# A change to a kernel

A Trainium2 kernel in raw Bass for eight cores. Each change is traced through the code before it is run; then its result is given, and at the end why.

## The inputs

From the reference program:

~~~python
D_MODEL = 2048
BATCH = 4
SEQ = 2048
DEPTH = 1
DEC_BATCH = 128
DEC_SEQ = 4
PAST_LEN = 16384
PAGE_SIZE = 128
CHUNK = 128
HEAD_DIM_A = 128
D_A = D_MODEL
H_A = D_A // HEAD_DIM_A
D_B = D_MODEL
K_CONV = 31
D_FF = 5632
EPS = 1e-6
SPLITS = (D_A, 2 * D_A, 2 * D_A + D_B, 2 * D_A + 2 * D_B, 2 * D_A + 2 * D_B + D_MODEL)
D_IN = 2 * D_A + 2 * D_B + 2 * D_MODEL
kernel_name = "hybrid_gmlp_conformer_conv_decode_step"
def setup_inputs(seed: int = 0) -> dict:
    key = jax.random.key(seed)
    ks = jax.random.split(key, 24)
    f32 = jnp.float32
    def nrm(k, shape, scale):
        return jax.random.normal(k, shape, f32) * scale
    def gain(k, shape):
        return 1.0 + 0.02 * jax.random.normal(k, shape, f32)
    L = DEPTH
    return {
        "x_prompt": nrm(ks[0], (BATCH, SEQ, D_MODEL), 1.0),
        "x_sample": nrm(ks[1], (DEC_BATCH, DEC_SEQ, D_MODEL), 1.0),
        "cache_conv": nrm(ks[2], (L, DEC_BATCH, K_CONV - 1, D_B), 0.5),
        "ffn1_norm": gain(ks[3], (L, D_MODEL)),
        "ffn1_w_gu": nrm(ks[4], (L, D_MODEL, 2 * D_FF), D_MODEL ** -0.5),
        "ffn1_w_down": nrm(ks[5], (L, D_FF, D_MODEL), D_FF ** -0.5),
        "mix_norm": gain(ks[6], (L, D_MODEL)),
        "w_in": nrm(ks[7], (L, D_MODEL, D_IN), D_MODEL ** -0.5),
        "w_s": nrm(ks[8], (L, H_A, CHUNK, CHUNK), CHUNK ** -0.5),
        "b_s": gain(ks[9], (L, H_A, CHUNK)),
        "ln_v_g": gain(ks[10], (L, D_A)),
        "ln_v_b": nrm(ks[11], (L, D_A), 0.02),
        "w_pa": nrm(ks[12], (L, D_A, D_MODEL), D_A ** -0.5),
        "w_dw": nrm(ks[13], (L, K_CONV, D_B), K_CONV ** -0.5),
        "b_dw": nrm(ks[14], (L, D_B), 0.02),
        "ln_c_g": gain(ks[15], (L, D_B)),
        "ln_c_b": nrm(ks[16], (L, D_B), 0.02),
        "w_pb": nrm(ks[17], (L, D_B, D_MODEL), D_B ** -0.5),
        "w_out": nrm(ks[18], (L, D_MODEL, D_MODEL), D_MODEL ** -0.5),
        "ffn2_norm": gain(ks[19], (L, D_MODEL)),
        "ffn2_w_gu": nrm(ks[20], (L, D_MODEL, 2 * D_FF), D_MODEL ** -0.5),
        "ffn2_w_down": nrm(ks[21], (L, D_FF, D_MODEL), D_FF ** -0.5),
        "final_norm": gain(ks[22], (D_MODEL,)),
    }
~~~

## The kernel

This version passes the check below. Parts that the changes do not touch are left out, as marked.

~~~python
import numpy as np
import concourse.bass as bass
import concourse.mybir as mybir
from concourse.bass_utils import run_bass_kernel_spmd
F32 = mybir.dt.float32
BF16 = mybir.dt.bfloat16
AF = mybir.ActivationFunctionType
ALU = mybir.AluOpType
D = 2048
KC = 16
DFF = 5632
NT = 1118
NB = 1088
EPS = 1e-6
ENGS = ["pe", "act", "dve", "pool", "sp"]
SEG_A = [(0, 364), (364, 364), (728, 390)]
SEG_B = [(0, 364), (364, 364), (728, 360)]
XOFF = [0, 23296, 46592]
PV_F1, PV_MIX, PV_F2, PV_FIN, PV_LCG, PV_LCB, PV_LVG, PV_LVB = range(8)
PV_BDW = 8 * 16
NPV = 8 * 16 + 64
NSLOT = 4
SLOT_B = 8192
SKEW = 3
OFF_PV = 0
OFF_ONES = OFF_PV + NPV * 4
OFF_EPS = OFF_ONES + 256
OFF_WST = OFF_EPS + 16
OFF_MS = OFF_WST + 4096
OFF_MSKC = OFF_MS + 2048
OFF_VST = OFF_MSKC + 64
OFF_MV = OFF_VST + 1728
OFF_RS = OFF_MV + 80
OFF_NM = OFF_RS + 48
OFF_SLOTS = 9280
assert OFF_NM + 48 <= OFF_SLOTS
OFF_A = OFF_SLOTS + NSLOT * SLOT_B
OFF_V = OFF_A
OFF_US = OFF_A + 36864
OFF_B = OFF_A + 71680
OFF_T = OFF_B + 71552
T_BYTES = 27520
ARENA_B = OFF_T + T_BYTES
class Plan:
    def __init__(self):
        self.q = {e: [] for e in ENGS}
        self.n = {e: 0 for e in ENGS}
        self.waited = {e: {} for e in ENGS}
        self.dcnt = {}
        self.needed = {e: set() for e in ENGS}
    def wait(self, eng, ev):
        if ev is None:
            return
        k, v = ev
        if self.waited[eng].get(k, 0) >= v:
            return
        self.waited[eng][k] = v
        if k in self.needed:
            self.needed[k].add(v)
        self.q[eng].append(("wait", k, v))
    def op(self, eng, fn, deps=()):
        for d in deps:
            self.wait(eng, d)
        self.n[eng] += 1
        self.q[eng].append(("op", fn, self.n[eng]))
        return (eng, self.n[eng])
    def dma(self, eng, out, in_, semkey, deps=()):
        for d in deps:
            self.wait(eng, d)
        c = self.dcnt.get(semkey, 0) + 16
        self.dcnt[semkey] = c
        self.q[eng].append(("dma", out, in_, semkey))
        return (semkey, c)
    def last(self, eng):
        return (eng, self.n[eng]) if self.n[eng] > 0 else None
class Ring:
    def __init__(self, items):
        self.items = items
        self.i = 0
        self.free = [[] for _ in items]
    def get(self):
        idx = self.i % len(self.items)
        self.i += 1
        return idx, self.items[idx], list(self.free[idx])
    def release(self, idx, events):
        self.free[idx] = [e for e in events if e is not None]
def build_program():
    nc = bass.Bass("TRN2", target_bir_lowering=False)
    def din(name, shape):
        return nc.dram_tensor(name, shape, F32, kind="ExternalInput").ap()
    def dout(name, shape):
        return nc.dram_tensor(name, shape, F32, kind="ExternalOutput").ap()
# ... lines 93 to 120 left out
    xsp = [nc.dram_tensor("xsp%d" % s, [128, KC, SEG_A[s][1]], F32, kind="Internal").ap() for s in range(3)]
    gd = nc.dram_tensor("gd", [KC, 128, 4, 280], BF16, kind="Internal").ap()
    cd = nc.dram_tensor("cd", [KC, 128, 4, 272], BF16, kind="Internal").ap()
    P = Plan()
    with nc.sbuf_tensor("arena", [128, ARENA_B // 4], F32) as arena, \
            nc.psum_tensor("ps", [128, 8, 512], F32) as ps:
        def view(off, shape, dt=F32):
            esz = 4 if dt == F32 else 2
            n = int(np.prod(shape))
            a = arena[:, off // 4:(off + n * esz) // 4]
            if dt != F32:
                a = a.bitcast(dt)
            if len(shape) == 2:
                a = a.rearrange("p (a b) -> p a b", a=shape[0])
            elif len(shape) == 3:
                a = a.rearrange("p (a b c) -> p a b c", a=shape[0], b=shape[1])
            return a
        PV = view(OFF_PV, [NPV])
        ONES = view(OFF_ONES, [128], BF16)
        EPSV = view(OFF_EPS, [4])
        WST = view(OFF_WST, [16, 128], BF16)
        MS = view(OFF_MS, [16, 64], BF16)
        MSKC = view(OFF_MSKC, [32], BF16)
        WP = view(OFF_T + 19840, [KC, 144], BF16)
        VST = view(OFF_VST, [9, 48])
        MV = view(OFF_MV, [9, 2])
        RS = view(OFF_RS, [9])
        NM = view(OFF_NM, [9])
        slots = [view(OFF_SLOTS + i * SLOT_B, [4096], BF16) for i in range(NSLOT)]
        X1 = [view(OFF_A + XOFF[s], [KC, SEG_A[s][1]]) for s in range(3)]
        X2 = [view(OFF_B + XOFF[s], [KC, SEG_B[s][1]]) for s in range(3)]
        H = view(OFF_B, [KC, NT], BF16)
        HID1 = view(OFF_B + 35776, [11, NT], BF16)
        CN = view(OFF_B + 35776, [KC, NB], BF16)
        H2 = view(OFF_US, [KC, NB], BF16)
        HID2 = view(OFF_A, [11, NB], BF16)
        V = view(OFF_V, [9, D], BF16)
        MM_ = view(OFF_V, [KC, NB], BF16)
        US = view(OFF_US, [KC, NB], BF16)
        RSTD = view(OFF_T, [1120])
        SQR = Ring([view(OFF_T + 4480 + i * 784, [392], BF16) for i in range(4)])
        TMPS = Ring([view(OFF_T + 7616 + i * 1568, [392]) for i in range(3)])
        banks = Ring([ps[:, b, :] for b in range(6)])
        stat_banks = Ring([ps[:, b, :] for b in (6, 7)])
        wring = Ring(slots)
        def mm(out, lhsT, rhs, start, stop, deps=()):
            return P.op("pe", lambda e: e.matmul(out, lhsT, rhs, start=start, stop=stop), deps)
        def act(out, in_, func, deps=(), **kw):
            return P.op("act", lambda e: e.activation(out=out, in_=in_, func=func, **kw), deps)
        def tt(out, in0, in1, op, deps=()):
            return P.op("dve", lambda e: e.tensor_tensor(out=out, in0=in0, in1=in1, op=op), deps)
        def ts(out, in0, s1, s2, op0, op1, deps=()):
            return P.op("dve", lambda e: e.tensor_scalar(out=out, in0=in0, scalar1=s1, scalar2=s2,
                                                         op0=op0, op1=op1), deps)
        def stt(out, in0, scalar, in1, op0, op1, deps=()):
            return P.op("dve", lambda e: e.scalar_tensor_tensor(out=out, in0=in0, scalar=scalar, in1=in1,
                                                                op0=op0, op1=op1), deps)
        def recip(out, in_, deps=()):
            return P.op("dve", lambda e: e.reciprocal(out=out, in_=in_), deps)
        def memset(out, val, deps=()):
            return P.op("dve", lambda e: e.memset(out, val), deps)
        def pvc(g, k):
            return PV[:, g * 16 + k:g * 16 + k + 1]
        wseq = []
# ... lines 185 to 195 left out
        wahead = []
        def wissue(after=()):
            if wseq:
                src, n = wseq.pop(0)
                idx, slot, free = wring.get()
                wahead.append((idx, slot, P.dma("pool", slot[:, 0:n], src, "w%d" % idx, deps=free + list(after))))
        def wnext():
            return wahead.pop(0)
        def wdone(idx, events):
            wring.release(idx, events)
            wissue()
        def wk(slot):
            return slot[:, 0:4096].rearrange("p (k n) -> p k n", n=256)
        e_ones = memset(ONES, 1.0)
        e_eps = memset(EPSV, EPS)
        e_mv = memset(MV, 1.0)
        x_ev = {}
        def load_tokens(s, after=()):
            for g in range(4):
                x_ev[(s, g)] = P.dma("sp", X1[s][:, 4 * g:4 * g + 4, :], xin[s][:, 4 * g:4 * g + 4, :],
                                     "x%d_%d" % (s, g), deps=after)
        load_tokens(0)
        ev_pv = P.dma("sp", PV, pv_d, "c_pv")
        def rms_steps(gidx, Xs, Hout, segs, s, xdep, out):
            x0, n = segs[s]
            st = {}
            def square(k):
                si, sq, sfree = SQR.get()
                ea = act(sq[:, 0:n], Xs[s][:, k, 0:n], AF.Square, deps=[xdep(s, k)] + sfree)
                st[k] = (si, sq, ea)
            def step(k):
                def run():
                    if k == 0:
                        bi, bk, bfree = stat_banks.get()
                        st["bank"] = (bi, bk)
                        for q in range(3):
                            square(q)
                    else:
                        bfree = []
                    if k + 3 < KC:
                        square(k + 3)
                    si, sq, ea = st[k]
                    bi, bk = st["bank"]
                    lm = mm(bk[:, 0:n], ONES, sq[:, 0:n], k == 0, k == KC - 1, deps=[ea, e_ones] + bfree)
                    SQR.release(si, [lm])
                    st["mm"] = lm
                return run
            def finish():
                bi, bk = st["bank"]
                ea = act(RSTD[:, x0:x0 + n], bk[:, 0:n], AF.Sqrt, deps=[st["mm"], e_eps], bias=EPSV[:, 0:1],
                         scale=1.0 / D)
                stat_banks.release(bi, [ea])
                er = recip(RSTD[:, x0:x0 + n], RSTD[:, x0:x0 + n], deps=[ea])
                for k in range(KC):
                    o = Hout[:, k, x0:x0 + n] if Hout is not None else Xs[s][:, k, 0:n]
                    out[(s, k)] = stt(o, Xs[s][:, k, 0:n], pvc(gidx, k), RSTD[:, x0:x0 + n], ALU.mult, ALU.mult,
                                      deps=[er, ev_pv])
            return [step(k) for k in range(KC)] + [finish]
        def run_steps(steps, n):
            for _ in range(min(n, len(steps))):
                steps.pop(0)()
        def ffn(segs, Hv, HID, Xs, hready, seg_steps, tail_steps, dn_seg, x_final, hook, first_order):
            hid = {}
            hid_free = {0: None, 1: None, 2: None}
            def unit(slot, lev, jj, s, steps):
                x0, n = segs[s]
                W = wk(slot)
                gi_, bg, gfree = banks.get()
                ui_, bu, ufree = banks.get()
                lg = lu = None
                for k in range(KC):
                    lg = mm(bg[:, 0:n], W[:, k, 0:128], Hv[:, k, x0:x0 + n], k == 0, k == KC - 1,
                            deps=[lev, hready[(s, k)]] + (gfree if k == 0 else []))
                ti, tmp, tfree = TMPS.get()
                ea = act(tmp[:, 0:n], bg[:, 0:n], AF.Silu, deps=[lg] + tfree)
                banks.release(gi_, [ea])
                run_steps(steps, 3)
                for k in range(KC):
                    lu = mm(bu[:, 0:n], W[:, k, 128:256], Hv[:, k, x0:x0 + n], k == 0, k == KC - 1,
                            deps=(ufree if k == 0 else []))
                ed = tt(HID[:, jj, x0:x0 + n], tmp[:, 0:n], bu[:, 0:n], ALU.mult, deps=[ea, lu, hid_free[s]])
                banks.release(ui_, [ed])
                TMPS.release(ti, [ed])
                hid[s] = ed
                run_steps(steps, 3)
                return lu
            def down(W, m, mi, s, lev):
                x0, n = segs[s]
                bi, bk, bfree = banks.get()
                ld = None
                for jj in range(11):
                    ld = mm(bk[:, 0:n], W[:, jj, mi * 128:(mi + 1) * 128], HID[:, jj, x0:x0 + n], jj == 0, jj == 10,
                            deps=[lev, hid[s]] + (bfree if jj == 0 else []))
                ed = stt(Xs[s][:, m, 0:n], bk[:, 0:n], 0.5, Xs[s][:, m, 0:n], ALU.mult, ALU.add, deps=[ld])
                banks.release(bi, [ed])
                hid_free[s] = ld
                return ld, ed
            for gi in range(4):
                if gi == 0:
                    held = []
                    for jj in range(SKEW):
                        if not wahead:
                            wissue(hook("w", jj))
                        held.append(wnext())
                        hook("wl", jj, held[jj][2])
                    if not wahead:
                        wissue()
                    for (s, jj) in first_order:
                        wi, slot, lev = held[jj]
                        if (s, jj) == (1, 0):
                            run_steps(seg_steps.get(1, []), 99)
                        if (s, jj) == (2, 0):
                            run_steps(seg_steps.get(2, []), 99)
                        nxt = 1 if (s, jj) in first_order[:first_order.index((1, 0))] else 2
                        lu = unit(slot, lev, jj, s, seg_steps.get(nxt, []) if s < 2 else [])
                        if s == 2:
                            wdone(wi, [lu])
                for jj in range(SKEW if gi == 0 else 0, 11):
                    wi, slot, lev = wnext()
                    lu = None
                    for s in range(3):
                        lu = unit(slot, lev, jj, s, [])
                    wdone(wi, [lu])
                nm = 8 if gi < 3 else 8 - dn_seg
                for mp in range(nm):
                    wi, slot, lev = wnext()
                    W = slot[:, 0:2816].rearrange("p (j n) -> p j n", n=256)
                    ld = None
                    for mi in range(2):
                        for s in range(3):
                            ld, ed = down(W, mp * 2 + mi, mi, s, lev)
                            if gi == 3:
                                x_final[(s, mp * 2 + mi)] = ed
                    wdone(wi, [ld])
                hook("g", gi)
                if gi == 3:
                    held = []
                    for mp in range(nm, 8):
                        held.append((mp,) + wnext())
                    for s in range(3):
                        for (mp, wi, slot, lev) in held:
                            W = slot[:, 0:2816].rearrange("p (j n) -> p j n", n=256)
                            for mi in range(2):
                                ld, ed = down(W, mp * 2 + mi, mi, s, lev)
                                x_final[(s, mp * 2 + mi)] = ed
                                if s > 0:
                                    run_steps(tail_steps[s - 1], 3)
                            if s == 2:
                                wdone(wi, [ld])
                        if s > 0:
                            run_steps(tail_steps[s - 1], 99)
                        hook("s", s)
        h1 = {}
        steps1 = {s: rms_steps(PV_F1, X1, H, SEG_A, s, lambda s_, k: x_ev[(s_, k // 4)], h1) for s in range(3)}
        x1f = {}
        hm = {}
        stepsm = {s: rms_steps(PV_MIX, X1, H, SEG_A, s, lambda s_, k: x1f[(s_, k)], hm) for s in range(3)}
        sp_ev = {}
        DN_SEG = 3
        cst = {}
        def hook1(what, i, ev=None):
            if what == "w":
                return [] if i == 0 else [x_ev[(i - 1, 3)]]
            if what == "wl" and i < 2:
                load_tokens(i + 1, [ev])
            if what == "g" and i == 0:
                o = OFF_T + 12320
                WSTT = view(o, [16, 128])
                MT = view(o + 8192, [128])
                MSK = view(o + 8704, [64])
                WCOL = view(o + 8960, [16, 4])
                g_ev = P.last("pe")
                c_ev = None
                for dst, src in ((MT, maskt_d), (MSK[0:94], masks_d), (WCOL[0:94], wcol_d),
                                 (WSTT, wst_d)):
                    c_ev = P.dma("sp", dst, src, "c1", deps=[g_ev])
                cst["ev"] = c_ev
                cst["v"] = (WSTT, MT, MSK, WCOL)
                P.dma("sp", csso_o, cache[:, 4:30, :], "o_csso")
            if what == "g" and i == 1:
                WSTT, MT, MSK, WCOL = cst["v"]
                tt(WST, WSTT, MT.unsqueeze(1).to_broadcast([128, 16, 128]), ALU.mult, deps=[cst["ev"]])
                cst["done"] = tt(MS[0:94].rearrange("p h (i s) -> p h i s", s=16),
                                 WCOL[0:94].unsqueeze(3).to_broadcast([94, 16, 4, 16]),
                                 MSK[0:94].rearrange("p (i s) -> p i s", s=16).unsqueeze(1)
                                 .to_broadcast([94, 16, 4, 16]), ALU.mult)
            if what == "g" and i == 2:
                P.dma("pool", MSKC, mskc_d, "c_wp", deps=[cst["done"]])
                cst["wp"] = P.dma("pool", WP, wp_d, "c_wp")
            if what == "g" and i == 3:
                m1 = 16 - 2 * DN_SEG
                for s in range(3):
                    sp_ev[(s, 0)] = P.dma("sp", xsp[s][:, 0:m1, :], X1[s][:, 0:m1, :], "xsa%d" % s,
                                          deps=[x1f[(s, m1 - 1)]])
            if what == "s":
                m1 = 16 - 2 * DN_SEG
                sp_ev[(i, 1)] = P.dma("sp", xsp[i][:, m1:16, :], X1[i][:, m1:16, :], "xsb%d" % i,
                                      deps=[x1f[(i, 15)]])
            return []
        run_steps(steps1[0], 99)
        ffn(SEG_A, H, HID1, X1, h1, {1: steps1[1], 2: steps1[2]}, stepsm, DN_SEG, x1f, hook1,
            [(0, 0), (0, 1), (1, 0), (1, 1), (0, 2), (1, 2), (2, 0), (2, 1), (2, 2)])
        o = OFF_US
        WD = []
        for _i in range(2):
            WD.append(view(o, [4, 9, 128], BF16)); o += 9216
        CNPR = Ring([view(o + i * 2176, [4, 272], BF16) for i in range(2)]); o += 4352
        GS = [view(o + i * 1024, [4, 8, 16], BF16) for i in range(3)]; o += 3072
        GPB = [view(o + i * 2240, [4, 280], BF16) for i in range(3)]; o += 6720
        assert o <= OFF_US + 34816
        TSR = Ring([view(OFF_T + 7616 + i * 1568, [392]) for i in range(3)])
        GP = [view(OFF_T + 12320 + i * 2240, [4, 280], BF16) for i in range(3)]
        GTF = [view(OFF_T + 19040 + i * 376, [94]) for i in range(2)]
# ... lines 409 to 418 left out
        gw = {}
        cn_ev = {}
        x1_dead = []
        def glu_unit(c, slot, lev, s, steps):
            x0, n = SEG_A[s]
            W = wk(slot)
            bbi, bb, bbfree = banks.get()
            ai, ba, afree = banks.get()
            lb = la = None
            for k in range(KC):
                lb = mm(bb[:, 0:n], W[:, k, 128:256], H[:, k, x0:x0 + n], k == 0, k == KC - 1,
                        deps=[lev, hm[(s, k)]] + (bbfree if k == 0 else []))
            ti, tsg, tfree = TSR.get()
            ea = act(tsg[:, 0:n], bb[:, 0:n], AF.Sigmoid, deps=[lb] + tfree)
            banks.release(bbi, [ea])
            run_steps(steps, 3)
            for k in range(KC):
                la = mm(ba[:, 0:n], W[:, k, 0:128], H[:, k, x0:x0 + n], k == 0, k == KC - 1,
                        deps=(afree if k == 0 else []))
            G = GP[c % 3]
            np_ = n if s < 2 else 296
            q0 = 8 + x0 // 4
            eg = tt(G[:, :, q0:q0 + np_ // 4], tsg[:, 0:np_].rearrange("p (q r) -> p r q", r=4),
                    ba[:, 0:np_].rearrange("p (q r) -> p r q", r=4), ALU.mult, deps=[ea, la] + gp_free[c % 3])
            if s == 2:
                tt(G[:, :, 264:280], tsg[:, 296:360].rearrange("p (r s) -> p r s", s=16),
                   ba[:, 296:360].rearrange("p (r s) -> p r s", s=16), ALU.mult)
                tt(G[:, 2:4, 0:1], tsg[:, 360:362].rearrange("p (r s) -> p r s", s=1),
                   ba[:, 360:362].rearrange("p (r s) -> p r s", s=1), ALU.mult)
                tt(G[:, :, 1:8], tsg[:, 362:390].rearrange("p (q r) -> p r q", r=4),
                   ba[:, 362:390].rearrange("p (q r) -> p r q", r=4), ALU.mult)
                eg = tt(GTF[c % 2], tsg[:, 266:360], ba[:, 266:360], ALU.mult, deps=gtf_free[c % 2])
                gl[c] = eg
            banks.release(ai, [eg])
            TSR.release(ti, [eg])
            run_steps(steps, 3)
            return la
        def glu_out(c):
            ev = P.dma("sp", gd[c], GP[c % 3], "gw%d" % (c % 3), deps=[gl[c]])
            gp_free[c % 3] = [ev]
            od = P.dma("sp", cst_o[:, c, :], GTF[c % 2], "o_cst%d" % (c % 2))
            gtf_free[c % 2] = [od]
            gw[c] = ev
        def glu_in():
            c = len(sh)
            if c not in gw or (c >= 3 and c - 3 not in cn_ev):
                return
            r = None
            for j in range(4):
                r = P.dma("sp", GPB[c % 3][32 * j:32 * j + 32], gd[c].rearrange("(g c) j n -> j c g n", g=4)[j],
                          "gr%d" % (c % 3), deps=[gw[c]] + gpb_free[c % 3] + x1_dead)
            sh[c] = r
        def conv_weights(c):
            wp = WP[:, c]
            e = None
            for h in range(2):
                e = tt(WD[c % 2][:, 2 * h:2 * h + 2].rearrange("p g b (i c) -> p (g b i) c", c=32),
                       MSKC.unsqueeze(1).to_broadcast([128, 72, 32]),
                       wp[:, 72 * h:72 * h + 72].unsqueeze(2).to_broadcast([128, 72, 32]), ALU.mult,
                       deps=[cst["wp"]] + wd_free[c % 2] + x1_dead)
            return e
        def conv_cache(c):
            return P.dma("pool", GS[c % 3], cachep[:, c].rearrange("p g (q s) -> p g q s", s=16), "gs%d" % (c % 3),
                         deps=gs_free[c % 3] + x1_dead)
# ... lines 483 to 511 left out
        for s in range(3):
            for c in range(SKEW):
                wi, slot, lev = held[c]
                la = glu_unit(c, slot, lev, s, stepsm[2])
                if s == 2:
                    wdone(wi, [la])
                    if c == 0:
                        x1_dead = [hm[(0, 15)], hm[(1, 15)], hm[(2, 15)]] + list(sp_ev.values())
                    glu_out(c)
                    glu_in()
            if s == 0:
                run_steps(stepsm[2], 99)
        for c in range(3):
            cg[c] = conv_cache(c)
        cw[0] = conv_weights(0)
        cw[1] = conv_weights(1)
        order = {3: [0], 4: [1, 2], 5: [3, 4]}
        for c in range(SKEW, KC):
            wi, slot, lev = wnext()
            la = None
            for s in range(3):
                la = glu_unit(c, slot, lev, s, [])
            wdone(wi, [la])
            glu_out(c)
            glu_in()
# ... lines 537 to 544 left out
        MEAN = view(OFF_T, [NB])
        RSC = view(OFF_T + 4352, [NB])
        SQC = Ring([view(OFF_T + 8704 + i * 768, [384], BF16) for i in range(6)])
        TBR = Ring([view(OFF_US + i * 4352, [NB]) for i in range(8)])
        TBR.free = [[wd_free[0][0], wd_free[1][0]] + [cn_ev[c] for c in range(KC)] for _ in range(8)]
        BSB = view(OFF_T + 19328, [D])
        bs_ev = P.dma("sp", BSB, bsr_d.to_broadcast([128, D]), "bs", deps=gp_free[0] + gp_free[1] + gp_free[2]
                      + gtf_free[0] + gtf_free[1] + [cw[KC - 1]])
        def rowsum(q):
            def run():
                rbi, rbk, rbfree = banks.get()
                erw = mm(rbk[:, 0:512], ONES, WST[:, 4 * q:4 * q + 4, :].rearrange("p a b -> p (a b)"), True, True,
                         deps=rbfree + [cst["done"]])
                for hh in range(4):
                    h = 4 * q + hh
                    e = stt(BSB[:, h * 128:(h + 1) * 128], rbk[:, hh * 128:(hh + 1) * 128], pvc(PV_LVB, h),
                            BSB[:, h * 128:(h + 1) * 128], ALU.mult, ALU.add, deps=[erw, bs_ev])
                banks.release(rbi, [e])
            return run
        t_dead = [gl[KC - 1], hm[(2, 15)]]
        lnst = {}
        def ln_square(s, k):
            x0, n = SEG_B[s]
            si, sq, sfree = SQC.get()
            ea = act(sq[:, 0:n], CN[:, k, x0:x0 + n], AF.Square, deps=[cn_ev[k]] + t_dead + sfree)
            lnst[(s, k)] = (si, sq, ea)
# ... lines 571 to 596 left out
        def ln_root():
            e4 = act(RSC, RSC, AF.Sqrt, deps=[lnst["e3"], e_eps], bias=EPSV[:, 0:1], scale=1.0)
            lnst["e5"] = recip(RSC, RSC, deps=[e4])
        def nothing():
            pass
        pend = []
        cn_fin = {}
        def ln_apply(k):
            def run():
                ti, tb, tfree = TBR.get()
                e6 = tt(tb, CN[:, k, :], MEAN, ALU.subtract, deps=[lnst["e5"]] + tfree)
                e7 = tt(tb, tb, RSC, ALU.mult, deps=[e6])
                pend.append((k, ti, tb, e7))
            return run
        def ln_silu(ks):
            def run():
                for (kk, tj, tbb, e) in [p_ for p_ in pend if p_[0] in ks]:
                    act(CN[:, kk, 0:1024].rearrange("p (q r) -> p r q", r=4),
                        tbb.rearrange("p (r n) -> p r n", n=272)[:, :, 0:256], AF.Silu, deps=[e],
                        scale=pvc(PV_LCG, kk), bias=pvc(PV_LCB, kk))
                    e9 = act(CN[:, kk, 1024:1088].rearrange("p (r s) -> p r s", s=16),
                             tbb.rearrange("p (r n) -> p r n", n=272)[:, :, 256:272], AF.Silu, deps=[e],
                             scale=pvc(PV_LCG, kk), bias=pvc(PV_LCB, kk))
                    TBR.release(tj, [e9])
                    cn_fin[kk] = e9
            return run
# ... lines 623 to 634 left out
        def v_stat(t, rows, nb, eg):
            e = P.op("dve", lambda e, t=t, rows=rows, nb=nb: e.bn_stats(
                out=VST[0:rows, t, nb * 6:nb * 6 + 6], in_=V[0:rows, t, nb * 256:(nb + 1) * 256]), deps=[eg])
            if nb == 7:
                st_ev[t] = P.op("dve", lambda e, t=t, rows=rows: e.bn_aggr(out=MV[0:rows, t, :],
                                                                           in_=VST[0:rows, t, :]),
                                deps=[e, e_mv])
        for nb in range(8):
            wi, slot, lev = wnext()
            W = wk(slot)
            lm = None
            for (t, rows, hc) in vt:
# ... lines 647 to 650 left out
                eg = act(V[0:rows, t, nb * 256:(nb + 1) * 256], bk[0:rows, 0:256], AF.Gelu_apprx_tanh,
                         deps=[lm] + v_wait)
                banks.release(bi, [eg])
                v_stats.append((t, rows, nb, eg))
# ... lines 655 to 670 left out
        VT = [view(OFF_US + 6272 + i * 8192, [D]) for i in range(2)]
        LNG = view(OFF_US + 6272 + 16384, [D])
        LNB = [view(OFF_US + 6272 + 24576, [992]), view(OFF_T + 12800, [1056])]
# ... lines 674 to 683 left out
        def v_out(vtile, rows, out, e_in, key):
            e1 = tt(vtile[0:rows], vtile[0:rows], LNG[0:rows], ALU.mult, deps=[e_in, ln_ev])
            tt(vtile[0:rows, 0:992], vtile[0:rows, 0:992], LNB[0][0:rows], ALU.add, deps=[e1])
            e2 = tt(vtile[0:rows, 992:2048], vtile[0:rows, 992:2048], LNB[1][0:rows], ALU.add, deps=[e1])
            return P.dma("sp", out, vtile[0:rows], key, deps=[e2])
# ... lines 689 to 695 left out
        us_after = []
        def u_unit(c, W, ci, s, lev):
            x0, n = SEG_B[s]
            bi, bk, bfree = banks.get()
            lm = None
            for k in range(KC):
                lm = mm(bk[:, 0:n], W[:, k, ci * 128:(ci + 1) * 128], H[:, k, x0:x0 + n], k == 0, k == KC - 1,
                        deps=[lev] + (bfree if k == 0 else []))
            u_ev[c] = act(U32[c % 2][:, x0:x0 + n], bk[:, 0:n], AF.Gelu_apprx_tanh, deps=[lm] + u_free[c % 2])
            banks.release(bi, [u_ev[c]])
            return lm
# ... lines 707 to 734 left out
        for cp_ in range(8):
            wi, slot, lev = wnext()
            W = wk(slot)
# ... lines 738 to 751 left out
        SAR = Ring([view(OFF_T + i * 1472, [364]) for i in range(2)])
        SBR = Ring([view(OFF_T + 2944 + i * 1472, [364]) for i in range(2)])
        TAR = Ring([(view(OFF_T + 5888 + i * 2944, [364]), view(OFF_T + 7360 + i * 2944, [364])) for i in range(2)])
# ... lines 755 to 796 left out
        for mg in range(4):
            for s in range(3):
                rl[(s, mg)] = P.dma("sp", X2[s][:, 4 * mg:4 * mg + 4, :],
                                    xsp[s][:, 4 * mg:4 * mg + 4, 0:SEG_B[s][1]], "xr%d_%d" % (s, mg),
                                    deps=[lya, lyb, lgb, sp_ev[(s, 0)], sp_ev[(s, 1)]])
        x2f = {}
        h2 = {}
        steps2 = {s: rms_steps(PV_F2, X2, H2, SEG_B, s, lambda s_, k: x2f[(s_, k)], h2) for s in range(3)}
        def out_unit(W, mi, m, s, lev):
            x0, n = SEG_B[s]
            bi, bk, bfree = banks.get()
            lm = None
            for k in range(KC):
                lm = mm(bk[:, 0:n], W[:, k, mi * 128:(mi + 1) * 128], MM_[:, k, x0:x0 + n], k == 0, k == KC - 1,
                        deps=[lev, m_ev] + (bfree if k == 0 else []))
            x2f[(s, m)] = tt(X2[s][:, m, :], bk[:, 0:n], X2[s][:, m, :], ALU.add, deps=[lm, rl[(s, m // 4)]])
            banks.release(bi, [x2f[(s, m)]])
            return lm
        OUT_SEG = 3
        for mp in range(8 - OUT_SEG):
            wi, slot, lev = wnext()
            lm = None
            for mi in range(2):
                for s in range(3):
                    lm = out_unit(wk(slot), mi, mp * 2 + mi, s, lev)
            wdone(wi, [lm])
        held = [(mp,) + wnext() for mp in range(8 - OUT_SEG, 8)]
        for s in range(3):
            for (mp, wi, slot, lev) in held:
                for mi in range(2):
                    lm = out_unit(wk(slot), mi, mp * 2 + mi, s, lev)
                    if s > 0:
                        run_steps(steps2[s - 1], 3)
                if s == 2:
                    wdone(wi, [lm])
            if s > 0:
                run_steps(steps2[s - 1], 99)
        x3f = {}
        yf = {}
        stepsf = {s: rms_steps(PV_FIN, X2, None, SEG_B, s, lambda s_, k: x3f[(s_, k)], yf) for s in range(3)}
        def hook2(what, i, ev=None):
            return []
        ffn(SEG_B, H2, HID2, X2, h2, {1: steps2[2]}, stepsf, 3, x3f, hook2,
            [(s, jj) for s in range(3) for jj in range(SKEW)])
        run_steps(stepsf[2], 99)
        for s in range(3):
            x0, n = SEG_B[s]
            for g in range(4):
                P.dma("sp", y_o[:, 4 * g:4 * g + 4, x0:x0 + n], X2[s][:, 4 * g:4 * g + 4, :], "o_y",
# ... lines 846 to 850 left out
        with contextlib.ExitStack() as stack:
            esem = {e: stack.enter_context(nc.semaphore("s_" + e)) for e in ("pe", "act", "dve", "pool")}
            dsem = {k: stack.enter_context(nc.semaphore("d_" + k)) for k in dkeys}
# ... lines 854 to 875 left out
            def _(e):
                emit("pe", e)
            @block.scalar
            def _(e):
                emit("act", e)
            @block.vector
            def _(e):
                emit("dve", e)
            @block.gpsimd
            def _(e):
                emit("pool", e)
            @block.sync
            def _(e):
                emit("sp", e)
    return nc
_CACHE = {}
def _consts():
    jj = np.arange(128)
    maskt = (jj[:, None] <= jj[None, :]).astype(np.float32)
    p = np.arange(64)
    pj, ps_ = p // 16, p % 16
    masks = np.zeros((94, 64), np.float32)
    masks[0:64] = ((ps_[:, None] == ps_[None, :]) & (pj[:, None] <= pj[None, :])).astype(np.float32)
    mskc = np.tile(np.eye(32, dtype=np.float32), (4, 1))
    return maskt, masks, mskc
def _pack_cols(ws, tiles):
    out = np.empty((len(tiles), 128, 4096), np.float32)
    for t, ranges in enumerate(tiles):
        blk = np.concatenate([ws[a][:, c0:c0 + n] for (a, c0, n) in ranges], axis=1)
        out[t] = blk.reshape(16, 128, 256).transpose(1, 0, 2).reshape(128, 4096)
    return out
def _pack_down(w):
    out = np.empty((32, 128, 2816), np.float32)
    for g in range(4):
        for mp in range(8):
            blk = w[g * 1408:(g + 1) * 1408, mp * 256:(mp + 1) * 256]
            out[g * 8 + mp] = blk.reshape(11, 128, 256).transpose(1, 0, 2).reshape(128, 2816)
    return out
def _pack_taps(wd):
    wp = np.zeros((4, 32, KC, 4, 9, 4), np.float32)
    w = wd.reshape(31, KC, 4, 32)
    for j in range(4):
        for b in range(9):
            for i in range(4):
                k = 4 * b + j - i - 2
                if 0 <= k <= 30:
                    wp[j, :, :, :, b, i] = w[k].transpose(2, 0, 1)
    return wp.reshape(128, KC, 144)
def _pack_cache(cc):
    out = np.zeros((4, 32, KC, 4, 8, 16), np.float32)
    c = cc.reshape(16, 30, KC, 4, 32)
    for j in range(4):
        for q in range(8):
            rr = 4 * q + j - 2
            if rr >= 0:
                out[j, :, :, :, q, :] = c[:, rr].transpose(3, 1, 2, 0)
    return out.reshape(128, KC, 4, 128)
def kernel(x_prompt, x_sample, cache_conv, ffn1_norm, ffn1_w_gu, ffn1_w_down, mix_norm,
# ... lines 934 to 936 left out
    A = lambda a: np.ascontiguousarray(np.asarray(a, dtype=f32))
# ... lines 938 to 946 left out
    pv[:, PV_BDW:] = np.tile(A(b_dw[0]).reshape(64, 32).T, (4, 1))
# ... lines 948 to 969 left out
        b, hf = c // 2, c % 2
# ... lines 971 to 977 left out
        for s, (x0, n) in enumerate(SEG_A):
# ... lines 979 to 984 left out
    R = res.results
# ... lines 986 to 992 left out
        b, hf = c // 2, c % 2
# ... lines 994 to 1006 left out
~~~

## The check

Each version is built for the chip and then run in the instruction-level simulator with its race detector on. The run must end, and the outputs must be finite and agree with the reference within bounds. A version can fail by a data race, a semaphore race, a deadlock, NaN or inf, wrong values, a read of memory that it has not written, or a refusal by the build. The simulator fills memory that was never written with NaN and refuses most reads of bytes that still belong to an earlier tile. The race detector takes semaphore waits and drains, with what follows from them, as order. Queue order serves between TensorE's matmuls and transposes, except in the row-tile case below; on another engine it does not order a compute instruction's write after an earlier compute instruction's read, whatever the distance. It also counts as data races, when nothing orders them, two engines on one PSUM bank and 32-partition quadrant, reads included; two matmuls from different row tiles of one tiling mode into one bank and quadrant; and two Pool instructions in which different Q7 cores both read or both write the same 16 partitions, the cores being counted from each operand's start partition. A wait on an engine's compute instruction covers its earlier compute instructions. Most reads of SBUF or PSUM bytes last written under another tensor's name are refused, padding included.

## Change 1, to the kernel above

~~~diff
--- before.py
+++ after.py
@@ -160,6 +160,7 @@
         RSTD = view(OFF_T, [1120])
         SQR = Ring([view(OFF_T + 4480 + i * 784, [392], BF16) for i in range(4)])
         TMPS = Ring([view(OFF_T + 7616 + i * 1568, [392]) for i in range(3)])
+        ACC = [view(OFF_T + 12320, [392]), view(OFF_T + 13888, [392]), view(OFF_T + 24448, [392])]
         banks = Ring([ps[:, b, :] for b in range(6)])
         stat_banks = Ring([ps[:, b, :] for b in (6, 7)])
         wring = Ring(slots)
@@ -216,7 +217,23 @@
                                      "x%d_%d" % (s, g), deps=after)
         load_tokens(0)
         ev_pv = P.dma("sp", PV, pv_d, "c_pv")
-        def rms_steps(gidx, Xs, Hout, segs, s, xdep, out):
+        load_tokens(1, [x_ev[(0, 3)]])
+        def warm(n):
+            bi, bk, bfree = banks.get()
+            lm = None
+            for i in range(n):
+                lm = mm(bk[:, 0:128], ONES, ONES, True, True, deps=[e_ones] + (bfree if i == 0 else []))
+            banks.release(bi, [lm])
+        def norm_rows(gidx, Xs, Hout, x0, n, s, bank, lm, out):
+            bi, bk = bank
+            ea = act(RSTD[:, x0:x0 + n], bk[:, 0:n], AF.Sqrt, deps=[lm, e_eps], bias=EPSV[:, 0:1], scale=1.0 / D)
+            stat_banks.release(bi, [ea])
+            er = recip(RSTD[:, x0:x0 + n], RSTD[:, x0:x0 + n], deps=[ea])
+            for k in range(KC):
+                o = Hout[:, k, x0:x0 + n] if Hout is not None else Xs[s][:, k, 0:n]
+                out[(s, k)] = stt(o, Xs[s][:, k, 0:n], pvc(gidx, k), RSTD[:, x0:x0 + n], ALU.mult, ALU.mult,
+                                  deps=[er, ev_pv])
+        def rms_steps(gidx, Xs, Hout, segs, s, xdep, out, nwarm):
             x0, n = segs[s]
             st = {}
             def square(k):
@@ -236,48 +253,87 @@
                         square(k + 3)
                     si, sq, ea = st[k]
                     bi, bk = st["bank"]
+                    if nwarm:
+                        warm(nwarm)
                     lm = mm(bk[:, 0:n], ONES, sq[:, 0:n], k == 0, k == KC - 1, deps=[ea, e_ones] + bfree)
                     SQR.release(si, [lm])
                     st["mm"] = lm
                 return run
             def finish():
-                bi, bk = st["bank"]
-                ea = act(RSTD[:, x0:x0 + n], bk[:, 0:n], AF.Sqrt, deps=[st["mm"], e_eps], bias=EPSV[:, 0:1],
-                         scale=1.0 / D)
-                stat_banks.release(bi, [ea])
-                er = recip(RSTD[:, x0:x0 + n], RSTD[:, x0:x0 + n], deps=[ea])
-                for k in range(KC):
-                    o = Hout[:, k, x0:x0 + n] if Hout is not None else Xs[s][:, k, 0:n]
-                    out[(s, k)] = stt(o, Xs[s][:, k, 0:n], pvc(gidx, k), RSTD[:, x0:x0 + n], ALU.mult, ALU.mult,
-                                      deps=[er, ev_pv])
+                norm_rows(gidx, Xs, Hout, x0, n, s, st["bank"], st["mm"], out)
             return [step(k) for k in range(KC)] + [finish]
+        class RowNorm:
+            def __init__(self, gidx, Xs, Hout, segs, s, out):
+                self.a = (gidx, Xs, Hout, s, out)
+                self.x0, self.n = segs[s]
+                self.acc = ACC[s][:, 0:self.n]
+                self.sqs = []
+                self.ev = None
+            def square(self, k, dep):
+                Xs, s = self.a[1], self.a[3]
+                si, sq, sfree = SQR.get()
+                ea = act(sq[:, 0:self.n], Xs[s][:, k, 0:self.n], AF.Square, deps=[dep] + sfree)
+                self.sqs.append((si, sq[:, 0:self.n], ea))
+            def add(self):
+                if not self.sqs:
+                    return
+                (si, sq, ea) = self.sqs.pop(0)
+                if self.ev is None:
+                    self.ev = ts(self.acc, sq, 1.0, 0.0, ALU.mult, ALU.add, deps=[ea])
+                else:
+                    self.ev = tt(self.acc, self.acc, sq, ALU.add, deps=[ea, self.ev])
+                SQR.release(si, [self.ev])
+            def row(self, k, dep):
+                self.add()
+                self.square(k, dep)
+            def split(self):
+                n = self.n
+                hi_, hi, hf = SQR.get()
+                lo_, lo, lf = SQR.get()
+                e1 = ts(hi[:, 0:n], self.acc, 1.0, 0.0, ALU.mult, ALU.add, deps=[self.ev] + hf)
+                e2 = tt(lo[:, 0:n], self.acc, hi[:, 0:n], ALU.subtract, deps=[e1] + lf)
+                bi, bk, bfree = stat_banks.get()
+                l1 = mm(bk[:, 0:n], ONES, hi[:, 0:n], True, False, deps=[e1, e_ones] + bfree)
+                l2 = mm(bk[:, 0:n], ONES, lo[:, 0:n], False, False, deps=[e2])
+                SQR.release(hi_, [l1])
+                SQR.release(lo_, [l2])
+                self.bank = (bi, bk)
+            def finish(self):
+                gidx, Xs, Hout, s, out = self.a
+                si, sq, ea = self.sqs.pop(0)
+                lm = mm(self.bank[1][:, 0:self.n], ONES, sq, False, True, deps=[ea])
+                SQR.release(si, [lm])
+                norm_rows(gidx, Xs, Hout, self.x0, self.n, s, self.bank, lm, out)
         def run_steps(steps, n):
             for _ in range(min(n, len(steps))):
                 steps.pop(0)()
-        def ffn(segs, Hv, HID, Xs, hready, seg_steps, tail_steps, dn_seg, x_final, hook, first_order):
+        def ffn(segs, Hv, HID, Xs, hready, prep, norms, dn_seg, x_final, hook, first_order):
             hid = {}
             hid_free = {0: None, 1: None, 2: None}
-            def unit(slot, lev, jj, s, steps):
+            def unit(slot, lev, jj, s, paced=False, mid=None):
                 x0, n = segs[s]
                 W = wk(slot)
                 gi_, bg, gfree = banks.get()
                 ui_, bu, ufree = banks.get()
                 lg = lu = None
-                for k in range(KC):
-                    lg = mm(bg[:, 0:n], W[:, k, 0:128], Hv[:, k, x0:x0 + n], k == 0, k == KC - 1,
-                            deps=[lev, hready[(s, k)]] + (gfree if k == 0 else []))
                 ti, tmp, tfree = TMPS.get()
-                ea = act(tmp[:, 0:n], bg[:, 0:n], AF.Silu, deps=[lg] + tfree)
-                banks.release(gi_, [ea])
-                run_steps(steps, 3)
-                for k in range(KC):
-                    lu = mm(bu[:, 0:n], W[:, k, 128:256], Hv[:, k, x0:x0 + n], k == 0, k == KC - 1,
-                            deps=(ufree if k == 0 else []))
+                for h in range(1 if paced else 2):
+                    for k in range(KC):
+                        if paced or h == 0:
+                            lg = mm(bg[:, 0:n], W[:, k, 0:128], Hv[:, k, x0:x0 + n], k == 0, k == KC - 1,
+                                    deps=[lev, hready[(s, k)]] + (gfree if k == 0 else []))
+                        if paced or h == 1:
+                            lu = mm(bu[:, 0:n], W[:, k, 128:256], Hv[:, k, x0:x0 + n], k == 0, k == KC - 1,
+                                    deps=(ufree if k == 0 else []))
+                    if h == 0:
+                        ea = act(tmp[:, 0:n], bg[:, 0:n], AF.Silu, deps=[lg] + tfree)
+                        banks.release(gi_, [ea])
+                        if mid:
+                            mid()
                 ed = tt(HID[:, jj, x0:x0 + n], tmp[:, 0:n], bu[:, 0:n], ALU.mult, deps=[ea, lu, hid_free[s]])
                 banks.release(ui_, [ed])
                 TMPS.release(ti, [ed])
                 hid[s] = ed
-                run_steps(steps, 3)
                 return lu
             def down(W, m, mi, s, lev):
                 x0, n = segs[s]
@@ -299,22 +355,20 @@
                         held.append(wnext())
                         hook("wl", jj, held[jj][2])
                     if not wahead:
-                        wissue()
+                        wissue(hook("w4", 0))
                     for (s, jj) in first_order:
                         wi, slot, lev = held[jj]
-                        if (s, jj) == (1, 0):
-                            run_steps(seg_steps.get(1, []), 99)
-                        if (s, jj) == (2, 0):
-                            run_steps(seg_steps.get(2, []), 99)
-                        nxt = 1 if (s, jj) in first_order[:first_order.index((1, 0))] else 2
-                        lu = unit(slot, lev, jj, s, seg_steps.get(nxt, []) if s < 2 else [])
+                        before, mid = prep.get((s, jj), (None, None))
+                        if before:
+                            before()
+                        lu = unit(slot, lev, jj, s, jj == 0, mid)
                         if s == 2:
                             wdone(wi, [lu])
                 for jj in range(SKEW if gi == 0 else 0, 11):
                     wi, slot, lev = wnext()
                     lu = None
                     for s in range(3):
-                        lu = unit(slot, lev, jj, s, [])
+                        lu = unit(slot, lev, jj, s)
                     wdone(wi, [lu])
                 nm = 8 if gi < 3 else 8 - dn_seg
                 for mp in range(nm):
@@ -326,6 +380,7 @@
                             ld, ed = down(W, mp * 2 + mi, mi, s, lev)
                             if gi == 3:
                                 x_final[(s, mp * 2 + mi)] = ed
+                                norms[s].row(mp * 2 + mi, ed)
                     wdone(wi, [ld])
                 hook("g", gi)
                 if gi == 3:
@@ -336,28 +391,40 @@
                         for (mp, wi, slot, lev) in held:
                             W = slot[:, 0:2816].rearrange("p (j n) -> p j n", n=256)
                             for mi in range(2):
-                                ld, ed = down(W, mp * 2 + mi, mi, s, lev)
-                                x_final[(s, mp * 2 + mi)] = ed
-                                if s > 0:
-                                    run_steps(tail_steps[s - 1], 3)
+                                m = mp * 2 + mi
+                                if m == 10 and s == 0:
+                                    for q in range(3):
+                                        norms[q].add()
+                                if m == 15:
+                                    norms[s].add()
+                                    norms[s].split()
+                                ld, ed = down(W, m, mi, s, lev)
+                                x_final[(s, m)] = ed
+                                if m == 15:
+                                    norms[s].square(m, ed)
+                                else:
+                                    norms[s].row(m, ed)
+                                if s > 0 and m == 10:
+                                    norms[s - 1].finish()
                             if s == 2:
                                 wdone(wi, [ld])
-                        if s > 0:
-                            run_steps(tail_steps[s - 1], 99)
                         hook("s", s)
         h1 = {}
-        steps1 = {s: rms_steps(PV_F1, X1, H, SEG_A, s, lambda s_, k: x_ev[(s_, k // 4)], h1) for s in range(3)}
+        steps1 = {s: rms_steps(PV_F1, X1, H, SEG_A, s, lambda s_, k: x_ev[(s_, k // 4)], h1, 5 if s == 0 else 0)
+                  for s in range(3)}
         x1f = {}
         hm = {}
-        stepsm = {s: rms_steps(PV_MIX, X1, H, SEG_A, s, lambda s_, k: x1f[(s_, k)], hm) for s in range(3)}
+        normm = [RowNorm(PV_MIX, X1, H, SEG_A, s, hm) for s in range(3)]
         sp_ev = {}
         DN_SEG = 3
         cst = {}
         def hook1(what, i, ev=None):
             if what == "w":
-                return [] if i == 0 else [x_ev[(i - 1, 3)]]
-            if what == "wl" and i < 2:
-                load_tokens(i + 1, [ev])
+                return [x_ev[((0, 1), (1, 1), (1, 3))[i]]]
+            if what == "w4":
+                return [x_ev[(2, 1)]]
+            if what == "wl" and i == 1:
+                load_tokens(2, [ev])
             if what == "g" and i == 0:
                 o = OFF_T + 12320
                 WSTT = view(o, [16, 128])
@@ -393,8 +460,12 @@
                                       deps=[x1f[(i, 15)]])
             return []
         run_steps(steps1[0], 99)
-        ffn(SEG_A, H, HID1, X1, h1, {1: steps1[1], 2: steps1[2]}, stepsm, DN_SEG, x1f, hook1,
-            [(0, 0), (0, 1), (1, 0), (1, 1), (0, 2), (1, 2), (2, 0), (2, 1), (2, 2)])
+        warm(30)
+        ffn(SEG_A, H, HID1, X1, h1,
+            {(1, 0): (lambda: run_steps(steps1[1], 99), None),
+             (1, 2): (None, lambda: run_steps(steps1[2], 99))},
+            normm, DN_SEG, x1f, hook1,
+            [(0, 0), (1, 0), (0, 1), (1, 1), (0, 2), (1, 2), (2, 0), (2, 1), (2, 2)])
         o = OFF_US
         WD = []
         for _i in range(2):
@@ -419,7 +490,7 @@
         gw = {}
         cn_ev = {}
         x1_dead = []
-        def glu_unit(c, slot, lev, s, steps):
+        def glu_unit(c, slot, lev, s):
             x0, n = SEG_A[s]
             W = wk(slot)
             bbi, bb, bbfree = banks.get()
@@ -431,7 +502,6 @@
             ti, tsg, tfree = TSR.get()
             ea = act(tsg[:, 0:n], bb[:, 0:n], AF.Sigmoid, deps=[lb] + tfree)
             banks.release(bbi, [ea])
-            run_steps(steps, 3)
             for k in range(KC):
                 la = mm(ba[:, 0:n], W[:, k, 0:128], H[:, k, x0:x0 + n], k == 0, k == KC - 1,
                         deps=(afree if k == 0 else []))
@@ -451,7 +521,6 @@
                 gl[c] = eg
             banks.release(ai, [eg])
             TSR.release(ti, [eg])
-            run_steps(steps, 3)
             return la
         def glu_out(c):
             ev = P.dma("sp", gd[c], GP[c % 3], "gw%d" % (c % 3), deps=[gl[c]])
@@ -512,15 +581,15 @@
         for s in range(3):
             for c in range(SKEW):
                 wi, slot, lev = held[c]
-                la = glu_unit(c, slot, lev, s, stepsm[2])
+                if (s, c) == (0, 1):
+                    normm[2].finish()
+                la = glu_unit(c, slot, lev, s)
                 if s == 2:
                     wdone(wi, [la])
                     if c == 0:
                         x1_dead = [hm[(0, 15)], hm[(1, 15)], hm[(2, 15)]] + list(sp_ev.values())
                     glu_out(c)
                     glu_in()
-            if s == 0:
-                run_steps(stepsm[2], 99)
         for c in range(3):
             cg[c] = conv_cache(c)
         cw[0] = conv_weights(0)
@@ -530,7 +599,7 @@
             wi, slot, lev = wnext()
             la = None
             for s in range(3):
-                la = glu_unit(c, slot, lev, s, [])
+                la = glu_unit(c, slot, lev, s)
             wdone(wi, [la])
             glu_out(c)
             glu_in()
@@ -801,7 +870,7 @@
                                     deps=[lya, lyb, lgb, sp_ev[(s, 0)], sp_ev[(s, 1)]])
         x2f = {}
         h2 = {}
-        steps2 = {s: rms_steps(PV_F2, X2, H2, SEG_B, s, lambda s_, k: x2f[(s_, k)], h2) for s in range(3)}
+        norm2 = [RowNorm(PV_F2, X2, H2, SEG_B, s, h2) for s in range(3)]
         def out_unit(W, mi, m, s, lev):
             x0, n = SEG_B[s]
             bi, bk, bfree = banks.get()
@@ -819,26 +888,36 @@
             for mi in range(2):
                 for s in range(3):
                     lm = out_unit(wk(slot), mi, mp * 2 + mi, s, lev)
+                    norm2[s].row(mp * 2 + mi, x2f[(s, mp * 2 + mi)])
             wdone(wi, [lm])
         held = [(mp,) + wnext() for mp in range(8 - OUT_SEG, 8)]
         for s in range(3):
             for (mp, wi, slot, lev) in held:
                 for mi in range(2):
-                    lm = out_unit(wk(slot), mi, mp * 2 + mi, s, lev)
-                    if s > 0:
-                        run_steps(steps2[s - 1], 3)
+                    m = mp * 2 + mi
+                    if m == 10 and s == 0:
+                        for q in range(3):
+                            norm2[q].add()
+                    if m == 15:
+                        norm2[s].add()
+                        norm2[s].split()
+                    lm = out_unit(wk(slot), mi, m, s, lev)
+                    if m == 15:
+                        norm2[s].square(m, x2f[(s, m)])
+                    else:
+                        norm2[s].row(m, x2f[(s, m)])
+                    if s > 0 and m == 10:
+                        norm2[s - 1].finish()
                 if s == 2:
                     wdone(wi, [lm])
-            if s > 0:
-                run_steps(steps2[s - 1], 99)
         x3f = {}
         yf = {}
-        stepsf = {s: rms_steps(PV_FIN, X2, None, SEG_B, s, lambda s_, k: x3f[(s_, k)], yf) for s in range(3)}
+        normf = [RowNorm(PV_FIN, X2, None, SEG_B, s, yf) for s in range(3)]
         def hook2(what, i, ev=None):
             return []
-        ffn(SEG_B, H2, HID2, X2, h2, {1: steps2[2]}, stepsf, 3, x3f, hook2,
+        ffn(SEG_B, H2, HID2, X2, h2, {(0, 1): (norm2[2].finish, None)}, normf, 3, x3f, hook2,
             [(s, jj) for s in range(3) for jj in range(SKEW)])
-        run_steps(stepsf[2], 99)
+        normf[2].finish()
         for s in range(3):
             x0, n = SEG_B[s]
             for g in range(4):
~~~

### Trace

1. Hunks in order.
 - `ACC`: three fp32 views in the T area.
 - Segment 1 is loaded at once; `warm` runs throwaway matmuls on the six-bank ring; `norm_rows` is factored out; `rms_steps` gains `nwarm`.
 - `RowNorm` sums squares on DVE, splits them into bf16 hi/lo, and uses three matmuls.
 - `unit` gets `paced` and `mid`; `first_order` and `prep` change.
 - Down loops call `row`, `add`, `split`, `square`, `finish`.
 - `hook1` changes the load waits.
 - `glu_unit` loses its steps; `normm[2].finish()` goes before GLU unit (0,1).
 - `norm2` and `normf` replace `steps2` and `stepsf`.

2. ACC bytes, relative to OFF_T. ACC[0] is 12320..13888, ACC[1] 13888..15456, ACC[2] 24448..26016. TMPS ends at 7616+3*1568=12320. WP is 19840..24448. T_BYTES is 27520. ACC[2] starts exactly where WP ends. WSTT (12320..20512) does share bytes with ACC[0] and ACC[1].

3. Is the first ACC write ordered after the WSTT read? The read is a DVE op at `hook("g", 1)`. The first write, `ts(self.acc, sq, ..., deps=[ea])`, comes in gi 3. `ea` is an ACT square waiting on `ed`, a gi-3 DVE instruction later than the WSTT read. DVE waits on `ea`, so the chain DVE read, `ed`, ACT, DVE write is closed by semaphores.

4. Can GP overwrite ACC early? GP[0] is 12320..14560 and GP[1] 14560..16800. The last reads of ACC[0] and ACC[1] are `e1` and `e2` in `split` for s=0 and 1. `l2` makes PE wait on `e2`, and every later DVE `ed` in the s=2 downs waits on a later PE `ld`. Any later DVE write in GP, including one in the omitted lines 409-418, is ordered by that. BSB (19328..27520) covers ACC[2], but its DMA waits on `cw[KC - 1]`, a DVE event far after the split.

5. Reuse of ACC by norm2. LNB[1] (12800..17024) and BSB were read by DVE in the printed lines; the norm2 `ts` waits on ACT, which waits on `x2f`, a later DVE event. GP's DMA reads were waited on by SP before the BSB load, whose `bs_ev` DVE waits on. What the omitted spatial lines place there is not visible; `x2f` also waits on PE through `lm`, which waits on `m_ev`.

6. SQR hands out slots by rotation without checking release. In the main down loop, squares are numbered j=0..29 (ten rows, three segments). `row` calls `add` before `square`, so square j is issued after square j-3 is released; slot j%4 is free. At m=10, s=0, the three adds empty all lists. Next slot is 30%4=2 (steps1 used 48, so base 0).
 - s=0: m10 takes 2, m11 3, m12 0, m13 1, m14 2; m15 adds row 14, hi takes 3, lo 0, square 15 takes 1.
 - s=1: m10 takes 2, then `norms[0].finish()` releases 1. m11 takes 3, m12 0, m13 1 (released), m14 2, hi 3, lo 0, square 15 takes 1.
 - s=2 repeats, and `normm[2].finish()` releases 1 before any other use of SQR.
 The rotation holds; norm2 and normf have the same count of 54, with only the starting index moved.

7. `SQR.release(hi_, [l1])` names only the PE reader, while `e2` on DVE also reads hi. Who next writes that slot? The m11 square of the next segment, on ACT, with `dep` = that row's `ed` or `x2f`. That is a DVE instruction after `e2`, and a wait on it covers `e2`. After s=2 the next SQR use again waits on a much later DVE event, and the MEAN overlay has `hm[(2, 15)]` in `t_dead`. The suspicion does not survive.

8. Sum count: rows 0..9 are added by row 1..9 calls plus the m=10 add; for s=1 and 2 the list is empty at their m10, so nothing is added twice. Rows 10..14 follow, the last by the add at m=15. Row 15 goes directly through the third matmul. Flags are start at `l1`, neither at `l2`, stop at `lm`, in one bank over the same columns. `acc = hi + lo` to about 16 bits, and squares were bf16 before too. Self waits `self.ev` and `e1` cover the same-engine read after write that the Trainium skill, under VectorE's DRAIN, says needs a semaphore.

9. Stat banks: `split` takes one, `finish` releases it. split 0 takes A, finish 0 precedes split 1 on B, finish 1 precedes split 2 on A. Other matmuls in between use banks 0..5. The Trainium skill's PSUM page says `first_mm` clears bits of its own bank and quadrants only, so an open group in bank 6 or 7 survives `warm` and `down`.

10. `warm`: 16 calls of five, then 30. Each waits on the bank's free events, and releases with its own `lm`. The next PE user waits on a PE event already issued, which completes. ONES is bf16 [128,128], written by DVE under `e_ones`. Nothing reads the result and no group is open in that ring then.

11. `unit` paced, jj=0: gate and up alternate in two banks, each waiting on its own free list at k=0; Silu comes after the loop with `lg`, DVE with `ea, lu`. Unpaced (1,2) with `mid`: the gate half ends, then `steps1[2]` runs with nwarm 0, touching only stat banks and SQR, then the up half. `bu` is reserved but nothing takes it. h1 for s=1 exists before (1,0), and h1 for s=2 before (2,0).

12. Load waits: x1 waits x(0,3); weight 0 waits x(0,1); weight 1 waits x(1,1); x2 waits weight 1; weight 2 waits x(1,3); weight 3 waits x(2,1). `load_tokens(2)` is called at `wl` i=1, so `x_ev[(2, 1)]` exists for `w4`. There is no cycle. PE's unit (0,0) needs only weight 0.

13. H and H2 writes. `finish` for s=0 writes H after `er`, behind `lm` on PE, itself behind all gi-3 gate/up reads. `hm[2]` is filled at GLU (0,1), before both `x1_dead` and any s=2 unit. In ffn2, (0,0) reads only segment 0, `norm2[2].finish` precedes (0,1). HID2 overlays MM_, and its first write waits on a PE `lu` after every out matmul. RSTD rewrites by ACT follow squares that wait on DVE events later than the earlier RSTD reads. normf writes X2 in place after `er`, which follows all squares; the y DMA's dependency line is left out and unchanged.

14. Legality: ts, tt with mixed fp32/bf16 SBUF operands at partition 0 are ordinary VectorE forms; accumulation is fp32. No omitted line is shown needing a removed name.

15. Nothing found stands as a fault. The riskiest access is the reuse of the hi slot with `e2` unlisted, closed by `deps=[dep] + sfree` where `dep` is a later DVE event. The remaining doubt is the hidden spatial lines over the ACC bytes. The forecast is that the version passes.

Verdict before the run: it passes the check (chance of passing: 88 in 100).

### Result

The version passed the check.

## Why change 1 passed

A near version failed with a data race:

~~~text
RaceCondition: Single-core race (core 0)
READ(arena) without proper synchronization with prior op WRITE(arena) which is Activation instruction #226, but this READ is only synchronized with Activation instructions through #225.
Prior Instruction I-24054 : ACT Activation out=[dt.bfloat16@arena_set+95272:[[106400, 128], [1, 364]]] in=[dt.float32@arena_set+21796:[[53200, 128], [1, 364]], 0, 1, 0] func=ActivationFunctionType.Square  update:S[s_act]++1
Current Instruction I-26566 : DVE TensorTensor out=[dt.float32@arena_set+52432:[[53200, 128], [1, 390]]] in=[dt.float32@arena_set+52432:[[53200, 128], [1, 390]], dt.bfloat16@arena_set+95272:[[106400, 128], [1, 390]]] op=AluOpType.add 
~~~

From that version to this one:

~~~diff
--- before.py
+++ after.py
@@ -276,4 +276,6 @@
                 self.sqs.append((si, sq[:, 0:self.n], ea))
             def add(self):
+                if not self.sqs:
+                    return
                 (si, sq, ea) = self.sqs.pop(0)
                 if self.ev is None:
@@ -283,6 +285,5 @@
                 SQR.release(si, [self.ev])
             def row(self, k, dep):
-                if self.sqs:
-                    self.add()
+                self.add()
                 self.square(k, dep)
             def split(self):
@@ -392,4 +393,7 @@
                             for mi in range(2):
                                 m = mp * 2 + mi
+                                if m == 10 and s == 0:
+                                    for q in range(3):
+                                        norms[q].add()
                                 if m == 15:
                                     norms[s].add()
@@ -892,4 +896,7 @@
                 for mi in range(2):
                     m = mp * 2 + mi
+                    if m == 10 and s == 0:
+                        for q in range(3):
+                            norm2[q].add()
                     if m == 15:
                         norm2[s].add()
~~~

The change could most easily have broken in `SQR.get()`. `Ring.get` rotates four slots and returns the stored free list, without checking whether the slot is still in use.

After the ten interleaved rows, each segment holds one pending row-9 square: slots 3, 0 and 1 for segments 0, 1 and 2. Then `for q in range(3): norms[q].add()` at `m == 10 and s == 0` empties all three before the order becomes segment by segment.

The near version lacks that loop. Its segment-0 rows 12 and 13 take slots 0 and 1 over unread squares.

The message shows the result. Output 52432 is `ACC[2]`, and bf16 offset 95272 is SQR slot 1. The ACT input at 21796 is `X1[1]` row 15. Segment 2's `row(10)` add waits only on its old square event. DVE's latest ACT wait is therefore the one for segment 1's row 14, #225, while #226 rewrites the slot.

Segment 1's pending slot 0 would also have been lost. Its last writer was the DVE `lo`, ordered through PE, so that would be silent wrong data (not run on its own).

The deciding rule comes from the code: a slot of `SQR`, whose square is read later than it is issued, is safe only if its release precedes the `get()` that reuses it. The passing version also clears `norm2` this way. The guards inside `add` and `row` are equivalent for these calls.

On a chip. No chip run of this version is shown, and a pass in the simulator leaves that open.

The trace in hindsight. The forecast was right. Step 6 decided it: it numbers 30 squares, notes that "the three adds empty all lists", and takes 2 as the next slot. Its slot sequence recounts correctly, with `finish` freeing slot 1 before the next segment's row 13. Step 8 correctly finds nothing added twice.

Step 7 names the wrong view in "the MEAN overlay has `hm[(2, 15)]` in `t_dead`". SQR is 4480..7616 from `OFF_T`; MEAN is 0..4352 and RSC is 4352..8704, so RSC overlays SQR. The only printed `t_dead` use is for SQC, from 8704, and the lines that first write MEAN and RSC are left out.

Step 11 is false in "touching only stat banks and SQR": `steps1[2]` ends with `finish`, which also writes `RSTD` and segment 2 of `H`. Neither is read by the up half of unit (1,2), so the step's conclusion stands.

Steps 4, 5 and 13 touched left-out lines. For this check the result settles step 15's doubt about hidden lines over the ACC bytes.

To carry over. When a rotating ring holds items consumed one step late and the loop changes from interleaved to segment by segment, list the slots still pending at the switch and check that each is consumed before `get()` returns it again.
